# A change to a kernel

A Trainium2 kernel in raw Bass. Each change is traced through the code before it is run; then its result is given, and at the end why.

## The inputs

From the reference program:

~~~python
D_MODEL = 2048
BATCH = 1
SEQ = 512
DEPTH = 1
DEC_BATCH = 8
DEC_SEQ = 4
PAST_LEN = 4096
PAGE_SIZE = 128
HEAD_DIM = 64
ATT_WIDTH = D_MODEL // 4
ATT_HEADS = ATT_WIDTH // HEAD_DIM
ATT_KV_HEADS = ATT_HEADS // 4
ATT_GROUP = ATT_HEADS // ATT_KV_HEADS
ATT_KV_WIDTH = ATT_KV_HEADS * HEAD_DIM
WINDOW = 128
N_BUCKETS = 32
MAX_DISTANCE = 128
POOL_WIDTH = D_MODEL // 4
POOL_WINDOWS = (2, 4, 8, 16)
POOL_GROUPS = len(POOL_WINDOWS)
POOL_GROUP_DIM = POOL_WIDTH // POOL_GROUPS
POOL_BUF = max(POOL_WINDOWS) - 1
GLA_HEADS = 4
GLA_VALUE_WIDTH = D_MODEL // 2
GLA_KEY_WIDTH = GLA_VALUE_WIDTH // 2
GLA_DK = GLA_KEY_WIDTH // GLA_HEADS
GLA_DV = GLA_VALUE_WIDTH // GLA_HEADS
GLA_GATE_RANK = 16
GLA_GATE_TAU = 16.0
GLA_CHUNK = 32
MIX_WIDTH = ATT_WIDTH + POOL_WIDTH + GLA_VALUE_WIDTH
IN_SPLITS = (ATT_WIDTH, ATT_KV_WIDTH, ATT_KV_WIDTH, POOL_WIDTH,
             GLA_KEY_WIDTH, GLA_KEY_WIDTH, GLA_VALUE_WIDTH, GLA_VALUE_WIDTH)
N_MOD = 6
EPS = 1e-6
def setup_inputs(seed: int = 0) -> dict:
    key = jax.random.key(seed)
    ks = jax.random.split(key, 24)
    f32 = jnp.float32
    def nrm(k, shape, s=1.0):
        return jax.random.normal(k, shape, f32) * s
    lb = min(WINDOW, PAST_LEN)
    return {
        'x_prompt': nrm(ks[0], (BATCH, SEQ, D_MODEL)),
        'x_sample': nrm(ks[1], (DEC_BATCH, DEC_SEQ, D_MODEL)),
        'cache_win_k': nrm(ks[2], (DEPTH, DEC_BATCH, lb, ATT_KV_HEADS, HEAD_DIM)),
        'cache_win_v': nrm(ks[3], (DEPTH, DEC_BATCH, lb, ATT_KV_HEADS, HEAD_DIM)),
        'state_pool': nrm(ks[4], (DEPTH, DEC_BATCH, POOL_BUF, POOL_WIDTH)),
        'state_gla': nrm(ks[5], (DEPTH, DEC_BATCH, GLA_HEADS, GLA_DK, GLA_DV), 4.0),
        'c_prompt': nrm(ks[6], (BATCH, D_MODEL)),
        'c_sample': nrm(ks[7], (DEC_BATCH, D_MODEL)),
        'w_ada': nrm(ks[8], (DEPTH, D_MODEL, N_MOD * D_MODEL), 0.5 * D_MODEL ** -0.5),
        'b_ada': nrm(ks[9], (DEPTH, N_MOD * D_MODEL), 0.02),
        'g_mix': 1.0 + nrm(ks[10], (DEPTH, D_MODEL), 0.05),
        'g_ffn': 1.0 + nrm(ks[11], (DEPTH, D_MODEL), 0.05),
        'w_in': nrm(ks[12], (DEPTH, D_MODEL, IN_WIDTH), D_MODEL ** -0.5),
        'w_out': nrm(ks[13], (DEPTH, MIX_WIDTH, D_MODEL), MIX_WIDTH ** -0.5),
        'rel_bias': nrm(ks[14], (N_BUCKETS, ATT_HEADS), 0.5),
        'sinks': nrm(ks[15], (DEPTH, ATT_HEADS)),
        'w_pool': nrm(ks[16], (DEPTH, POOL_GROUPS, POOL_GROUP_DIM, POOL_GROUP_DIM), POOL_GROUP_DIM ** -0.5),
        'pool_scale': 1.0 + nrm(ks[17], (DEPTH, POOL_WIDTH), 0.1),
        'w_a2': nrm(ks[18], (DEPTH, GLA_GATE_RANK, GLA_KEY_WIDTH), GLA_GATE_RANK ** -0.5),
        'b_a2': nrm(ks[19], (DEPTH, GLA_KEY_WIDTH), 0.1),
        'g_gla': 1.0 + nrm(ks[20], (DEPTH, GLA_VALUE_WIDTH), 0.05),
        'w_gu': nrm(ks[21], (DEPTH, D_MODEL, 2 * D_FF), D_MODEL ** -0.5),
        'w_down': nrm(ks[22], (DEPTH, D_FF, D_MODEL), D_FF ** -0.5),
        'g_final': 1.0 + nrm(ks[23], (D_MODEL,), 0.05),
    }
def setup_inputs(seed=0):
    import zlib
    import numpy as np
    out = dict(_drawn_inputs(seed))
    spreads = {}
    factors = {'g_ffn': 4.081, 'rel_bias': 4.451, 'sinks': 23.727, 'pool_scale': 4.315, 'g_gla': 8.0}
    for name, (base, spread) in spreads.items():
        noise = np.random.default_rng([zlib.crc32(name.encode()), seed]).standard_normal(out[name].shape)
        drawn = base * np.exp(spread * noise) if base else spread * noise
        out[name] = __import__('jax').numpy.asarray(drawn.astype(out[name].dtype))
    for name, factor in factors.items():
        out[name] = (out[name] * factor).astype(out[name].dtype)
    return out
~~~

## The kernel

This version passes the check below. Parts that the changes do not touch are left out, as marked.

~~~python
from contextlib import ExitStack
import numpy as np
import concourse.bass as bass
from concourse import mybir
F32 = mybir.dt.float32
F32R = mybir.dt.float32r
I32 = mybir.dt.int32
ALU = mybir.AluOpType
ACT = mybir.ActivationFunctionType
AX_X = mybir.AxisListType.X
P = 128
D = 2048
KT = D // P
SEQ, DEC_B, DEC_T = 512, 8, 4
HPT, HST = SEQ // 2, DEC_B * DEC_T // 2
HT = HPT + HST
NT = 2 * HT
WIN, HD, KVH, GRP = 128, 64, 2, 4
NB = SEQ // WIN
BUF = 15
GH, DK, DV = 4, 128, 256
# ... lines 22 to 28 stand in the diff
FC = 4
NFC = FT // FC
EPS = 1e-6
NEG = -1e30
NSEQ = 1 + DEC_B * DEC_T
LO_AT = 32
HU = 1024
POOL_COLS = 384
ADA_V = 8
V_W = 8 * ADA_V
W_V = {n: V_W + 2 * x + (ADA_V - 2) * sum(b < x for b in (4, 7))
       for x, n in enumerate(("k", "v", "q0", "q1", "block0", "q2", "q3", "block1", "ga"))}
V_U, V_U_STEP = W_V["ga"] + 2, 4 + ADA_V
V_HEAD, V_HEAD_STEP = V_U + 2 * V_U_STEP, 2 * 6 + 3 * ADA_V
HEAD_V = dict(gq=0, gk=2, block0=4, gv0=12, gv1=14, block1=16, gg0=24, gg1=26, block2=28)
V_OUT = V_HEAD + 4 * V_HEAD_STEP
V_FFN = V_OUT + 2 * KT
V_CHUNK = 2 * 2 * FC + KT * FC // 8
V_END = V_FFN + V_CHUNK * NFC
LEAD = 3
V_ALL = V_END + LEAD
RAW = 6
HIS = 4
AS, HB, CP = 4, 256, 32
W_TILES = ("k", "v", "q0", "q1", "q2", "q3", "ga")
HEAD_TILES = ("gq", "gk", "gv0", "gv1", "gg0", "gg1")
# ... lines 55 to 68 left out
def pcol(b, n=WIN):
    per = HPT // n
    return b % per * n + b // per * (HPT + 2 * HST)
# ... lines 72 to 96 left out
    out, at = {}, 0
# ... lines 98 to 142 left out
def build(nc, ins, outs):
    with ExitStack() as ctx:
        program(nc, ctx, ins, outs)
def program(nc, ctx, ins, outs):
# ... lines 147 to 149 left out
    def sb(name, shape, dt=F32, at=None):
        n = int(np.prod(shape[1:])) * 4
        if at is None:
            at = spot[0]
            spot[0] = (at + n + 31) // 32 * 32
        return nc.alloc_sbuf_tensor_at(name, shape, dt, offset=at)
# ... lines 156 to 182 left out
    VTK = sb("VTK", [P, NB + 1, P])
# ... lines 184 to 209 left out
    STD = sb("STD", [P, 32])
    UO = sb("UO", [P, 4, BUF])
    mk_at = spot[0]
    MK = sb("MK", [P, MSK_N])
    attn_end = spot[0]
    spot[0] = k_at
    GQ = sb("GQ", [P, NT])
    GK = sb("GK", [P, NT])
    KDT = sb("KDT", [P, NB + 1, P])
    spot[0] = d_at
    v_at = spot[0]
    GV = [sb(f"GV{i}", [P, NT]) for i in range(2)]
    GG = [sb(f"GG{i}", [P, NT], at=v_at + i * tile_b) for i in range(2)]
    GVT = sb("GVT", [P, NB + 1, DV])
    gb_at = spot[0]
    GB = sb("GB", [P, NT])
    GT = sb("GT", [P, NT])
    OT = sb("OT", [P, NB, DV], at=gb_at)
    EB = sb("EB", [P, NT])
    en_at = spot[0]
    EN = sb("EN", [P, NT])
    ED = sb("ED", [P, NT])
    KDM = sb("KDM", [32, DEC_B, P], at=en_at)
    QDM = sb("QDM", [P, DEC_B, 32])
# ... lines 234 to 239 stand in the diff
    ATD = sb("ATD", [32, 32])
    HP = sb("HP", [P, HP_N])
    gla_end = spot[0]
    x1_at = (nc.sbuf_usable_end - KT * tile_b) // 32 * 32
    X1 = sb("X1", [P, KT, NT], at=x1_at)
    assert max(attn_end, gla_end, end0) <= nc.sbuf_usable_end, (attn_end, gla_end, end0, nc.sbuf_usable_end)
    half_b = HT * 4
    part_b = KT // 2 * half_b
    HS = sb("HS", [P, 7, 2, KT // 2, HT], F32R, at=hs_at)
    hs_end = hs_at + 14 * part_b
    spot[0] = hs_at + 10 * part_b
    QX = [sb(f"QX{i}", [P, NT]) for i in range(2)]
    AC = sb("AC", [P, NT])
    RN = sb("RN", [P, NT])
    RNF = sb("RNF", [P, NT], at=hs_at)
    GR = [sb(f"GR{i}", [P, 4, HU], at=at) for i, at in enumerate((ar_at, wh_at))]
    dead_at = mod_at + 2 * KT * NSEQ * 4
    dead_end = cn_at + 4 * CST["ones"][0]
    WO = [[sb(f"WO{i}{part}", [P, HU], F32R, at=at) for part, at in enumerate(pair)]
          for i, pair in enumerate(((k_at, k_at + 4 * HU), (dead_at + 4 * HU, dead_at), (hs_end, dead_at + 8 * HU)))]
    WX, WY = ([sb(f"{n}{part}", [P, HU], F32R, at=at + 4 * HU * part) for part in range(2)]
              for n, at in (("WX", hs_at + 11 * part_b), ("WY", hs_at + 6 * part_b)))
    PLAIN_W = ((WO[0], WX, WY, WO[2]), (WO[0], WX, WO[1], WO[2]))
    W16, W167 = (sb(n, [P, HT], at=hs_end + 4 * HU + i * half_b) for i, n in enumerate(("W16", "W167")))
# ... lines 264 to 278 left out
    SQ = sb("SQ", [P, 2, 7, HT], F32R)
    assert spot[0] <= nc.sbuf_usable_end
    XD = nc.dram_tensor("x1_kept", (P, KT, NT), F32).ap()
    XQ = nc.dram_tensor("act_parts", (7, P, 2, 2 * NFC, HT), F32).ap()
    PJ = ctx.enter_context(nc.psum_tensor("PJ", [P, 4, 512], F32))
    PS = ctx.enter_context(nc.psum_tensor("PS", [P, 4, 512], F32))
    def prm(name):
        a, b = PRM[name]
        return PR[:, a:b]
    def cst(name):
        a, b = CST[name]
        return CN[:, a:b]
    ident, ones = cst("ident"), cst("ones")
    eps = cst("eps")
    def halves(ap):
        return ap.rearrange("p (a n) -> p a n", a=2)
    def pair(ap, stride, n):
        return bass.AP(ap.tensor, ap.offset, [ap.ap[0], [stride, 2], [1, n]], runtime_checks=ap.runtime_checks,
                       dep_tracking_offset=ap.dep_tracking_offset)
    def prompt(ap):
        return pair(ap, HPT + 2 * HST, HPT)
    def decode(ap):
        return ap[:, HPT:HPT + 2 * HST]
    def bank_prompt(ps):
# ... lines 303 to 308 stand in the diff
        "small_in x_in cs_zero csil neg_sinks "
        "hi lo used "
        "ada_used ada_rows ada_t mod_done mod_scaled "
        "xsq acc sum_done rms rstd nrm nrm_aff nrm_dec h_hi h_lo "
        "masks_in cache_in bias_kept bias_done qs_zero up_zero kv_out v_t v_tok "
        "dec_q_packed dec_scores dec_logits dec_max dec_shift dec_exp dec_sink_exp dec_recip dec_probs dec_turned "
        "dec_by_key dec_values dec_stored "
        "att_scores att_logits att_max att_shift att_exp att_sink_exp att_recip att_probs att_turned att_by_key "
        "att_values att_stored "
        "u_step ue_out pool_mm pool_done "
        "gla_zero head_in state_in gate_mm gate_x gate_abs gate_exp gate_ln log_gate gate_sums to_last exp_b "
        "exp_minus_b exp_to_last "
        "q_decayed q_by_seq k_to_last k_decayed k_turned k_by_token k_by_seq a_mm a_masked gv_turned gv_by_token "
        "chunk_mm state_up out_mm seq_mm seq_up dec_out_mm "
        "out_sq norm_rms norm_r out_scaled_a out_scaled_d out_turned mixed s_out state_out "
        "x1_tmp x1_done x1_acc x1_sq x1_out x1_out_a x1_out_b half_done "
        "hs_hi hs_lo x1_turned "
        "p_hi p_lo p_used combined w_hi w_lo w_used copied c11_read gate_b sums taken "
        "t_made af_hi af_lo parts_out "
        "table fin y_out").split()
    S = {n: ctx.enter_context(nc.semaphore(n)) for n in names}
    raw = [ctx.enter_context(nc.semaphore(f"raw{i}")) for i in range(RAW)]
    ada_in = [ctx.enter_context(nc.semaphore(f"ada_in{i}")) for i in range(AS)]
    group_in = [ctx.enter_context(nc.semaphore(f"group_in{i}")) for i in range(2)]
# ... lines 333 to 359 left out
    def columns(a):
        pro = slice(HST, HST + HPT) if a else slice(0, HPT)
        dec = slice(0, HST) if a else slice(HPT, HT)
# ... lines 363 to 367 left out
    def _(sp):
# ... lines 369 to 409 left out
        def load_group(s):
            if s == 0:
                sp.wait_ge(S["ada_used"], ADA_V * A_FIRST + AS * N_HB)
            elif s == 1:
                sp.wait_ge(S["used"], T_FFN)
            elif s < 4:
# ... lines 416 to 434 left out
        for k in range(KT):
            sp.wait_ge(S["fin"], k + 1)
            sp.dma_start(outs["yT"][:, k, :], X1[:, k, :]).then_inc(S["y_out"], 16)
        sp.wait_ge(S["y_out"], 16 * KT)
    @block.gpsimd
    def _(g):
        g.memset(CS[:, :, :], 0.0).then_inc(S["cs_zero"], 1)
        g.wait_ge(S["xsq"], 2)
        g.tensor_tensor(AC0[:, :], QX0[0][:, :], QX0[1][:, :], ALU.add).then_inc(S["acc"], 1)
        for k in range(2, KT):
            g.wait_ge(S["xsq"], k + 1)
            g.wait_ge(S["acc"], k - 1)
            g.tensor_tensor(AC0[:, :], AC0[:, :], QX0[k % 4][:, :], ALU.add).then_inc(S["acc"], 1)
        for k in range(KT):
# ... lines 449 to 455 left out
            g.tensor_tensor(td, td, MOD[:, k, 1:NSEQ], ALU.add).then_inc(S["nrm_dec"], 1)
# ... lines 457 to 476 left out
        for kv in range(KVH):
            g.tensor_tensor(SBT[:, kv], SBT[:, kv], mask("neg_dec").rearrange("p (g n) -> p g n", g=2), ALU.add)\
                .then_inc(S["bias_done"], 1)
        g.tensor_tensor(BT[:, :, :], BT[:, :, :], mask("neg").unsqueeze(1).broadcast_to([P, 8, 256]), ALU.add)\
            .then_inc(S["bias_done"], 1)
        g.wait_ge(S["bias_done"], 3)
        g.dma_start(HP[:, :], ins["head_params"][0]).then_inc(S["head_in"], 16)
        g.memset(ATT[:, :, :], 0.0).then_inc(S["gla_zero"], 1)
# ... lines 485 to 487 left out
        for n, t in enumerate((KTT, VTT)):
            g.dma_start(outs["kv_prompt"][n], t[:, pcol(NB - 1):pcol(NB - 1) + WIN]).then_inc(S["kv_out"], 16)
            g.dma_start(outs["kv_dec"][n], decode(t[:, :])).then_inc(S["kv_out"], 16)
        g.wait_ge(S["cache_in"], 96)
        g.dma_start(outs["k_past"], KC[:, :, DEC_T:WIN]).then_inc(S["kv_out"], 16)
        g.dma_start(outs["v_past"], VC[DEC_T:WIN, :, :]).then_inc(S["kv_out"], 16)
        step = 0
        for q in range(4):
# ... lines 496 to 498 left out
            for i in range(q + 1):
# ... lines 500 to 502 left out
                g.tensor_tensor(WA[i % 2][:, lo:], cur[:, lo:], cur[:, lo - n:16 + SEQ - n], ALU.add)\
                    .then_inc(S["u_step"], 1)
                g.tensor_tensor(WE[i % 2][:, :, lo - 1:], cur_e[:, :, lo - 1:],
                                cur_e[:, :, lo - 1 - n:BUF + DEC_T - n], ALU.add).then_inc(S["u_step"], 1)
# ... lines 507 to 512 left out
            g.tensor_scalar(cur[:, 32:], cur[:, 32:], 1.0 / (2 << q), None, ALU.mult).then_inc(S["u_step"], 1)
            g.tensor_scalar(cur_e[:, :, BUF:], cur_e[:, :, BUF:], 1.0 / (2 << q), None, ALU.mult)\
                .then_inc(S["u_step"], 1)
            step += 3
            g.wait_ge(S["u_step"], step)
            g.tensor_tensor(prompt(MIX[:, 4 + q, :]), cur[:, 16:].rearrange("p (a n) -> p a n", a=2),
                            UP[:, 16:].rearrange("p (a n) -> p a n", a=2), ALU.subtract).then_inc(S["u_step"], 1)
            for a in range(2):
                g.tensor_tensor(MIX[:, 4 + q, scol(4 * a):scol(4 * a) + HST].rearrange("p (b t) -> p b t", t=DEC_T),
                                cur_e[:, 4 * a:4 * a + 4, BUF:], UE[:, q, 4 * a:4 * a + 4, BUF:], ALU.subtract)\
                    .then_inc(S["u_step"], 1)
            g.tensor_copy(UO[:, q, :], UP[:, 16 + SEQ - BUF:]).then_inc(S["u_step"], 1)
            step += 4
        assert step == sum(U_STEPS)
        g.wait_ge(S["u_step"], step)
        for q in range(4):
            g.dma_start(outs["pool_dec"][:, q], UE[:, q, :, DEC_T:]).then_inc(S["ue_out"], 16)
        g.dma_start(outs["pool_prompt"], UO[:, :, :]).then_inc(S["ue_out"], 16)
        g.wait_ge(S["att_stored"], NB)
        g.wait_ge(S["kv_out"], 16 * 6)
        g.wait_ge(S["ue_out"], 80)
        g.memset(VR[:, :, :], 0.0).then_inc(S["gla_zero"], 1)
        for h in range(GH):
            if h:
                g.dma_start(HP[:, :], ins["head_params"][h]).then_inc(S["head_in"], 16)
# ... lines 538 to 544 stand in the diff
            g.wait_ge(S["mixed"], 2 * (h + 1))
        for k in range(0, KT, 4):
            g.dma_start(X1[:, k:k + 4, :], ins["xT"][:, k:k + 4, :]).then_inc(x1_in[k // 4], 16)
        def add_square(r, k, acc, square):
            g.wait_ge(S["x1_sq"], r * X1_STEPS + k + 1)
            g.wait_ge(S["x1_acc"], r * X1_SUMS + k + 1)
            g.tensor_tensor(acc[:, :], acc[:, :], square[:, :], ALU.add).then_inc(S["x1_acc"], 1)
        g.wait_ge(S["h_lo"], 2 * KT)
        g.memset(AC[:, :], 0.0).then_inc(S["x1_acc"], 1)
        for k in range(KT - 2):
            add_square(0, k, AC, QX[k % 2])
        g.wait_ge(S["mod_scaled"], 5)
        for b in range(4):
            kh, a = b % 2, b // 2
            td = X1[:, 8 * kh:8 * kh + 8, HT * a + columns(a)[1].start:HT * a + columns(a)[1].stop]
            seqs = slice(1 + HST * a, 1 + HST * a + HST)
            g.wait_ge(S["nrm"], KT + 2 * b + 2)
            g.tensor_tensor(td, td, MOD[:, 8 * kh:8 * kh + 8, seqs], ALU.mult).then_inc(S["nrm_dec"], 1)
            g.wait_ge(S["nrm_dec"], 2 * KT + 2 * b + 1)
            g.tensor_tensor(td, td, MOD[:, 2 * KT + 8 * kh:2 * KT + 8 * kh + 8, seqs], ALU.add)\
                .then_inc(S["nrm_dec"], 1)
        def load_parts(s, i, v):
            if i == 0:
                g.wait_ge(S["parts_out"], 64 * min(v + 1, NFC))
# ... lines 569 to 606 left out
    def _(a):
# ... lines 608 to 617 left out
        def rows(step, pair):
# ... lines 619 to 633 left out
        for b in range(A_FIRST):
# ... lines 635 to 651 left out
            rows(b, b % 2)
# ... lines 653 to 659 left out
        for n, name in enumerate(W_TILES[2:]):
            m, v = At(M_W[name]), At(T_W[name])
            hi(v + LEAD)
            if name == "q0":
                a.wait_ge(S["v_t"], 1)
                a.activation(VTK[:, 0:NB, :], PS[:, 0, :].rearrange("p (b d) -> p b d", b=NB), ACT.Copy)\
                    .then_inc(S["v_tok"], 1)
                a.wait_ge(S["v_t"], 2)
                a.activation(VTK[0:32, NB, :], PS[0:32, 1, 0:P], ACT.Copy).then_inc(S["v_tok"], 1)
            if name != "ga":
                rows(A_FIRST + n, (m + 1).mod(2))
# ... lines 671 to 695 left out
        for q in range(4):
            k0 = 1 if q == 0 else 0
            for n in range(4):
# ... lines 699 to 707 left out
                else:
                    if n == 1:
                        rows(A_FIRST + 4 + q, (m + 1).mod(2))
# ... lines 711 to 728 left out
        for h in range(GH):
            def head_rows(name):
                rows(hb_in_head(h, name), (at(h, name)[0] + 1).mod(2))
            def by_token(e):
                a.wait_ge(S["gv_turned"], 4 * h + 2 * e + 1)
                a.activation(GVT[:, 0:NB, P * e:P * e + P], PS[:, 0, :].rearrange("p (b d) -> p b d", b=NB),
                             ACT.Copy).then_inc(S["gv_by_token"], 1)
                a.wait_ge(S["gv_turned"], 4 * h + 2 * e + 2)
                a.activation(GVT[0:32, NB, P * e:P * e + P], PS[0:32, 1, 0:P], ACT.Copy).then_inc(S["gv_by_token"], 1)
# ... lines 738 to 741 left out
            a.wait_ge(S["att_stored"], NB)
            a.wait_ge(S["kv_out"], 16 * 6)
            evacuate(m, v + 1, GQ[:, :])
# ... lines 745 to 757 left out
            a.activation(EB[:, :], GT[:, :], ACT.Exp, scale=1.0 / TAU).then_inc(S["exp_b"], 1)
# ... lines 759 to 765 left out
            a.activation(KDT[:, 0:NB, :], PS[:, 0, :].rearrange("p (b d) -> p b d", b=NB), ACT.Copy)\
                .then_inc(S["k_by_token"], 1)
            a.wait_ge(S["k_turned"], 2 * h + 2)
            a.activation(KDT[0:32, NB, :], PS[0:32, 1, 0:P], ACT.Copy).then_inc(S["k_by_token"], 1)
# ... lines 770 to 778 left out
            m, v = at(h, "gg0")
            hi(v + LEAD)
            by_token(1)
            head_rows("gg0")
            hi(v + (1 + LEAD))
            evacuate(m, v + 1, GG[0][:, :], ACT.Silu)
            m, v = at(h, "gg1")
# ... lines 786 to 788 left out
            for b in range(NB):
                a.activation(OT[:, b, :], o_block(b), ACT.Square, accum_out=VR[:, 0, b:b + 1])\
                    .then_inc(S["out_sq"], 1)
            head_rows("gg1")
            hi(v + (1 + LEAD))
            a.wait_ge(S["dec_out_mm"], h + 1)
            a.activation(OTD[:, :], PS[0:32, 3, 0:DV], ACT.Square, accum_out=VR[0:32, 0, NB:NB + 1])\
                .then_inc(S["out_sq"], 1)
            a.wait_ge(S["out_sq"], (NB + 1) * (h + 1))
            a.activation(VR[:, 1, :], VR[:, 0, :], ACT.Sqrt, bias=eps, scale=1.0 / DV).then_inc(S["norm_rms"], 1)
            a.wait_ge(S["norm_r"], h + 1)
            for b in range(NB // 2):
                a.activation(OT[:, b, :], o_block(b), ACT.Copy, scale=VR[:, 2, b:b + 1]).then_inc(S["out_scaled_a"], 1)
            a.activation(OTD[:, :], PS[0:32, 3, 0:DV], ACT.Copy, scale=VR[0:32, 2, NB:NB + 1])\
# ... lines 803 to 833 left out
        def slot(s, i):
# ... lines 835 to 841 left out
            elif i == 2:
# ... lines 843 to 845 left out
            elif i == 3 and s < FT:
# ... lines 847 to 849 left out
            elif i == 6 and s < FT:
# ... lines 851 to 854 left out
        def parts_hi(p, n):
# ... lines 856 to 860 left out
            elif n == 1:
# ... lines 862 to 884 left out
        def plain_hi(s, j):
# ... lines 886 to 890 left out
            elif j >= 2:
# ... lines 892 to 933 left out
        for s in range(PLAIN, STEPS):
            u = s - (STEPS - DOWN)
            for i in range(7):
# ... lines 937 to 943 left out
                if 3 <= s <= FT and s % 4 in (0, 3):
# ... lines 945 to 948 left out
                    elif i == 3:
# ... lines 950 to 960 left out
    def _(d):
# ... lines 962 to 967 left out
        def mod_part(step, pair):
# ... lines 969 to 972 left out
            d.tensor_tensor(MOD[:, t:t + n, :], PJ[:, 2 * pair + 1, 0:n * NSEQ].rearrange("p (f s) -> p f s", f=n),
                            PR[:, at:at + n].unsqueeze(2).broadcast_to([P, n, NSEQ]), ALU.add).then_inc(S["mod_done"], 1)
        def scale_by(step, gain, first, n, k):
            d.wait_ge(S["mod_done"], step + 1)
            mod = MOD[:, first:first + n, :]
            d.scalar_tensor_tensor(out=mod, in0=mod, scalar=1.0,
                                   in1=prm(gain)[:, k:k + n].unsqueeze(2).broadcast_to([P, n, NSEQ]),
                                   op0=ALU.add, op1=ALU.mult).then_inc(S["mod_scaled"], 1)
        def nrm_x(k):
            d.tensor_tensor(MIX[:, k, :], MIX[:, k, :], RN0[:, :], ALU.mult).then_inc(S["nrm"], 1)
        def h_aff(k):
# ... lines 984 to 987 left out
            d.tensor_scalar(prompt(TM0[k % 4][:, :]), prompt(MIX[:, k, :]), MOD[:, KT + k, 0:1], MOD[:, k, 0:1],
                            ALU.mult, ALU.add).then_inc(S["nrm_aff"], 1)
# ... lines 990 to 1022 left out
        for n, name in enumerate(W_TILES[2:]):
            m, v = At(M_W[name]), At(T_W[name])
            lo(v + LEAD)
            if name == "ga":
# ... lines 1027 to 1033 left out
                for kv in range(KVH):
                    d.wait_ge(S["dec_scores"], kv + 1)
                    d.scalar_tensor_tensor(out=LS[:, kv].rearrange("p g n -> p (g n)"), in0=PS[:, kv, 0:320],
                                           scalar=HD ** -0.5, in1=SBT[:, kv].rearrange("p g n -> p (g n)"),
                                           op0=ALU.mult, op1=ALU.add).then_inc(S["dec_logits"], 1)
# ... lines 1039 to 1049 left out
                d.tensor_tensor(STD[:, 20:24], STD[:, 8:12], STD[:, 16:20], ALU.add).then_inc(S["dec_recip"], 1)
# ... lines 1051 to 1064 left out
        def normalise(job, k0):
# ... lines 1066 to 1068 left out
            d.tensor_tensor(st[:, 10:12], st[:, 4:6], st[:, 6:8], ALU.add).then_inc(S["att_recip"], 1)
# ... lines 1070 to 1076 left out
        for q in range(4):
            k0 = 1 if q == 0 else 0
            for n in range(4):
# ... lines 1080 to 1085 left out
                d.scalar_tensor_tensor(out=lg, in0=PS[:, n % 2, :].rearrange("p (j k) -> p j k", j=2)[:, :, 128 * k0:],
                                       scalar=HD ** -0.5, in1=BT[:, head:head + 2, 128 * k0:],
                                       op0=ALU.mult, op1=ALU.add).then_inc(S["att_logits"], 1)
# ... lines 1089 to 1102 left out
            d.wait_ge(S["att_values"], 4 * q + 4)
            d.tensor_copy(MIX[:, 0:4, pcol(q):pcol(q) + WIN], PS[:, 3, :].rearrange("p (j c) -> p j c", j=4))\
                .then_inc(S["att_stored"], 1)
            m, v = m + 1, v + 2
        def at(h, name):
            x = HEAD_TILES.index(name)
            return At(M_HEAD + 6 * h + x), At(T_HEAD + 12 * h + 2 * x)
        def mix_head(h):
            d.wait_ge(S["out_turned"], h + 1)
            for e in range(2):
                tile = MIX[:, 8 + 2 * h + e, :]
                g = HP_AT["g_gla"][0] + e
                gain = HP[:, g:g + 1]
                m = at(h, f"gg{e}")[0]
                d.wait_ge(freed[m.mod(2)], left(m))
                d.scalar_tensor_tensor(out=prompt(tile), in0=PS[:, e, :].rearrange("p (a n) -> p a n", a=2),
                                       scalar=gain, in1=prompt(GG[e][:, :]), op0=ALU.mult, op1=ALU.mult)
                d.scalar_tensor_tensor(out=decode(tile), in0=PS[:, 2, 32 * e:32 * e + 32], scalar=gain,
                                       in1=decode(GG[e][:, :]), op0=ALU.mult, op1=ALU.mult)\
                    .then_inc(S["mixed"], 1)
        for h in range(GH):
            def head_mod(name):
                mod_part(hb_in_head(h, name), (at(h, name)[0] + 1).mod(2))
            def update(c):
# ... lines 1127 to 1139 stand in the diff
            if h:
                mix_head(h - 1)
            lo(v + (1 + LEAD))
            head_mod("gq")
            v = at(h, "gk")[1]
            lo(v + LEAD)
            d.wait_ge(S["gate_mm"], h + 1)
            d.tensor_scalar(halves(GB[:, :]), PS[:, 0:2, 0:HT], HP[:, HP_AT["b_a2"][0]:HP_AT["b_a2"][1]], None,
                            ALU.add).then_inc(S["gate_x"], 1)
            d.wait_ge(S["gate_x"], h + 1)
            d.scalar_tensor_tensor(out=GT[:, :], in0=GB[:, :], scalar=-1.0, in1=GB[:, :], op0=ALU.mult,
                                   op1=ALU.max).then_inc(S["gate_abs"], 1)
            d.wait_ge(S["gate_ln"], h + 1)
            d.scalar_tensor_tensor(out=GB[:, :], in0=GB[:, :], scalar=0.0, in1=GT[:, :], op0=ALU.min,
                                   op1=ALU.subtract).then_inc(S["log_gate"], 1)
            d.wait_ge(S["log_gate"], h + 1)
            d.tensor_tensor_scan(GT[:, :], cst("chunk_reset"), GB[:, :], 0.0, ALU.mult, ALU.add)\
                .then_inc(S["gate_sums"], 1)
            d.wait_ge(S["gate_sums"], h + 1)
            b = prompt(GT[:, :]).rearrange("p a (c t) -> p a c t", t=CH)
            d.tensor_tensor(prompt(ED[:, :]).rearrange("p a (c t) -> p a c t", t=CH),
                            b[:, :, :, CH - 1:CH].broadcast_to([P, 2, HPT // CH, CH]), b, ALU.subtract)\
                .then_inc(S["to_last"], 1)
            b = decode(GT[:, :]).rearrange("p (s t) -> p s t", t=DEC_T)
# ... lines 1164 to 1169 left out
            d.scalar_tensor_tensor(out=GQ[:, :], in0=GQ[:, :], scalar=DK ** -0.5, in1=EB[:, :], op0=ALU.mult,
# ... lines 1171 to 1173 left out
            d.tensor_tensor(QDM[:, :, :], decode(GQ[:, :]).unsqueeze(1).broadcast_to([P, DEC_B, 32]),
# ... lines 1175 to 1178 left out
            m = at(h, "gk")[0]
            d.wait_ge(S["exp_to_last"], h + 1)
            d.wait_ge(freed[m.mod(2)], left(m))
            d.tensor_tensor(ED[:, :], ED[:, :], GK[:, :], ALU.mult).then_inc(S["k_to_last"], 1)
            d.wait_ge(S["k_to_last"], h + 1)
            d.wait_ge(S["exp_minus_b"], h + 1)
            d.tensor_tensor(GK[:, :], GK[:, :], EN[:, :], ALU.mult).then_inc(S["k_decayed"], 1)
            lo(v + LEAD)
            lo(v + (1 + LEAD))
            d.wait_ge(S["k_decayed"], h + 1)
            d.wait_ge(S["a_mm"], 2 * h + 2)
            d.wait_ge(S["k_by_token"], 2 * h + 2)
            d.tensor_tensor(KDM[:, :, :], KDT[0:32, NB, :].unsqueeze(1).broadcast_to([32, DEC_B, P]),
                            cst("dec_rows")[0:32, :].unsqueeze(2).broadcast_to([32, DEC_B, P]), ALU.mult)\
                .then_inc(S["k_by_seq"], 1)
            d.wait_ge(S["gla_zero"], 2)
            d.copy_predicated(ATT[:, :, :], cst("chunk_mask").bitcast(I32).unsqueeze(1).broadcast_to([P, NB, P]),
                              PS[:, 2, :].rearrange("p (b t) -> p b t", b=NB)).then_inc(S["a_masked"], 1)
            d.copy_predicated(ATD[:, :], cst("dec_mask")[0:32, :].bitcast(I32), PS[0:32, 3, 0:32])\
                .then_inc(S["a_masked"], 1)
            head_mod("gv0")
            v = at(h, "gv1")[1]
            lo(v + LEAD)
            lo(v + (1 + LEAD))
# ... lines 1203 to 1217 stand in the diff
                    lo(v + (1 + LEAD))
                if b == 5:
                    head_mod("gg1")
                last = scol(b) + DEC_T - 1
                d.wait_ge(S["seq_mm"], DEC_B * h + b + 1)
                d.scalar_tensor_tensor(out=SD[:, b, :], in0=SD[:, b, :], scalar=EB[:, last:last + 1],
                                       in1=PS[:, 2, 0:DV], op0=ALU.mult, op1=ALU.add)\
                    .then_inc(S["seq_up"], 1)
            d.wait_ge(S["norm_rms"], h + 1)
            d.reciprocal(VR[:, 2, :], VR[:, 1, :]).then_inc(S["norm_r"], 1)
            d.wait_ge(S["norm_r"], h + 1)
            for b in range(NB // 2, NB):
                d.tensor_scalar(OT[:, b, :], o_block(b), VR[:, 2, b:b + 1], None, ALU.mult)\
                    .then_inc(S["out_scaled_d"], 1)
        scale_by(A_FIRST + N_HB - 1, "g_ffn", 0, KT, 0)
        for k in range(KT):
            if k == 6:
                mix_head(GH - 1)
            d.wait_ge(S["h_hi"], KT + k + 1)
            d.tensor_tensor(HL[:, k, :], MIX[:, k, :], HH[:, k, :].bitcast(F32), ALU.subtract)\
                .then_inc(S["h_lo"], 1)
        def residual(m, k):
            tile = X1[:, k, :]
            gate = 3 * KT + k
# ... lines 1242 to 1245 left out
            d.scalar_tensor_tensor(out=prompt(tile), in0=bank_prompt(banks(m)), scalar=MOD[:, gate, 0:1],
                                   in1=prompt(tile), op0=ALU.mult, op1=ALU.add).then_inc(freed[m.mod(2)], 1)
            d.wait_ge(S["x1_tmp"], k + 1)
            d.tensor_tensor(decode(tile), decode(tile), SC[:, :], ALU.add).then_inc(S["x1_done"], 1)
# ... lines 1250 to 1263 left out
        def half_residual(k, w):
            last, gate, n = k - (KT - 2), 3 * KT + k, KT - 2 + 2 * w + k - (KT - 2)
            pro, dec = columns(w)
            src, x = PJ[:, 2 * At(M_OUT + k).mod(2) + w, 0:HT], X1[:, k, HT * w:HT * w + HT]
            if w:
                d.wait_ge(S["used"], T_FFN - 2 + 2 * last)
            else:
                d.wait_ge(S["half_done"], last + 1)
# ... lines 1272 to 1274 left out
            d.scalar_tensor_tensor(out=x[:, pro], in0=src[:, pro], scalar=MOD[:, gate, 0:1], in1=x[:, pro],
                                   op0=ALU.mult, op1=ALU.add)
            d.wait_ge(S["x1_tmp"], n + 1)
            d.tensor_tensor(x[:, dec], x[:, dec], SC[:, 0:HST], ALU.add).then_inc(S["x1_done"], 1)
# ... lines 1279 to 1282 left out
        def combine(s, n):
            a11, a21, a12, a22 = (weight_part(s, x) for x in ((0, 1, 2, 3) if s < FT else (0, 2, 1, 3)))
            if n == 0:
                d.wait_ge(group_in[s % 2], groups_in(s))
                d.tensor_tensor(a21, a21, a22, ALU.add).then_inc(S["combined"], 1)
            elif n == 1:
# ... lines 1289 to 1291 left out
            elif n == 2:
# ... lines 1293 to 1298 left out
        def add_part(src, dst, out):
            d.tensor_tensor(out[:, :], dst[:, :], src, ALU.add).then_inc(S["sums"], 1)
        def into_x1(s, n, src, row, a):
# ... lines 1302 to 1304 left out
            dec, pro = (slice(0, HST), slice(HST, HT)) if a else (slice(HPT, HT), slice(0, HPT))
# ... lines 1306 to 1311 left out
            mm = d.scalar_tensor_tensor(out=x[:, pro], in0=src[:, pro], scalar=MOD[:, KT + t, 0:1], in1=x[:, pro],
                                        op0=ALU.mult, op1=ALU.add)
            if n == 0:
                mm.then_inc(S["c11_read"], 1)
            elif n > 1:
                mm.then_inc(S["taken"], 1)
            d.wait_ge(S["x1_tmp"], tmp + 1)
            d.tensor_tensor(x[:, dec], x[:, dec], SC[:, 0:HST], ALU.add).then_inc(S["x1_done"], 1)
# ... lines 1320 to 1329 left out
        def slot(s, i):
# ... lines 1331 to 1333 left out
            elif i == 3 and s >= FT:
                d.wait_ge(S["w_used"], nth(s, 3))
                into_x1(s, 0, x[:, 0, 0:HT], 0, 0)
            elif i == 4:
# ... lines 1338 to 1340 left out
            elif i == 5:
# ... lines 1342 to 1347 left out
            elif i == 6:
# ... lines 1349 to 1361 left out
            elif i == 5 and s + 1 < STEPS:
# ... lines 1363 to 1365 left out
        def turn_parts(p, n):
# ... lines 1367 to 1375 left out
            elif n == 1:
                d.wait_ge(S["t_made"], 4 * p + 3)
                d.tensor_tensor(t4, b21, t2, ALU.subtract).then_inc(S["t_made"], 1)
            elif n == 2:
# ... lines 1380 to 1474 left out
    def _(e):
# ... lines 1476 to 1512 left out
        def joined(*sides):
            out = {}
            for s in sides:
                for k, jobs in s.items():
                    out.setdefault(k, []).extend(jobs)
# ... lines 1518 to 1568 left out
        def v_by_token():
            e.wait_ge(freed[M_W["v"] % 2], left(At(M_W["v"])))
            e.wait_ge(S["rms"], 1)
            for b in range(NB):
                mm = e.transpose(PS[:, 0, WIN * b:WIN * b + WIN], VTT[:, pcol(b):pcol(b) + WIN], ident)
            mm.then_inc(S["v_t"], 1)
            e.transpose(PS[0:32, 1, 0:P], decode(VTT[:, :]), ident).then_inc(S["v_t"], 1)
        def dec_scores():
# ... lines 1577 to 1579 left out
            for kv in range(KVH):
                rows = slice(HD * kv, HD * kv + HD)
                for b in range(DEC_B):
                    out = PS[32 * (b % 4):32 * (b % 4) + 32, kv, 160 * (b // 4):160 * (b // 4) + 160]
                    e.matmul(out[:, 0:WIN], QS[rows, b, :], KC[rows, b, :], start=True, stop=True)
                    mm = e.matmul(out[:, WIN:160], QS[rows, b, :], decode(KTT[rows, :]), start=True, stop=True)
# ... lines 1586 to 1594 left out
        def dec_values():
            e.wait_ge(S["dec_by_key"], 2)
            for kv in range(KVH):
                rows = slice(HD * kv, HD * kv + HD)
                for b in range(DEC_B):
                    n, r = 2 * kv + b // 4, 32 * (b % 4)
                    out = PS[rows, 0, 16 * b:16 * b + 16]
                    e.matmul(out, VC[:, b, rows], PT[0][:, n, r:r + 16], start=True, stop=False)
                    mm = e.matmul(out, VTK[0:32, NB, rows], PTN[:, n, r:r + 16], start=False, stop=True)
            mm.then_inc(S["dec_values"], 1)
        project_two(At(0), At(0), 0, A_FIRST)
        jobs = {"q0": {4: [v_by_token]}, "ga": {4: [dec_scores], 10: [dec_turn], 13: [dec_values]}}
        for n, name in enumerate(W_TILES[2:]):
            m, side = At(M_W[name]), jobs.get(name, {})
# ... lines 1609 to 1612 left out
        def scores(q, pair):
# ... lines 1614 to 1618 left out
            for j in range(2):
                for kb in range(1 if q == 0 else 0, 2):
                    keys, at = pcol(q - 1 + kb), 256 * j + WIN * kb
                    for kv in range(KVH):
                        rows = slice(HD * kv, HD * kv + HD)
                        mm = e.matmul(PS[:, kv, at:at + WIN], MIX[rows, 2 * pair + j, pcol(q):pcol(q) + WIN],
                                      KTT[rows, keys:keys + WIN], start=True, stop=True)
# ... lines 1626 to 1637 left out
        def values(q, pair):
# ... lines 1639 to 1642 left out
            for j in range(2):
                for kb in range(k0, 2):
                    for kv in range(KVH):
                        rows = slice(HD * kv, HD * kv + HD)
                        mm = e.matmul(PS[rows, 3, WIN * (2 * pair + j):WIN * (2 * pair + j) + WIN],
                                      VTK[:, q - 1 + kb, rows], PT[kv][:, 2 * j + kb, :], start=(kb == k0),
# ... lines 1649 to 1662 left out
        def o_turn(h):
# ... lines 1664 to 1666 left out
            for x in range(2):
                for b in range(NB):
# ... lines 1669 to 1671 left out
        for h in range(GH):
            def gates():
                e.wait_ge(S["head_in"], 16 * (h + 1))
# ... lines 1675 to 1681 left out
            def pool_group():
                e.wait_ge(S["att_stored"], NB)
# ... lines 1684 to 1689 left out
            def k_by_token():
                e.wait_ge(S["k_to_last"], h + 1)
                for b in range(NB):
                    mm = e.transpose(PS[:, 0, P * b:P * b + P], ED[:, pcol(b):pcol(b) + P], ident)
                mm.then_inc(S["k_turned"], 1)
                e.transpose(PS[0:32, 1, 0:P], decode(ED[:, :]), ident).then_inc(S["k_turned"], 1)
            def inside():
                e.wait_ge(S["q_decayed"], h + 1)
                e.wait_ge(S["k_decayed"], h + 1)
                e.wait_ge(S["pool_done"], h + 1)
                for b in range(NB):
                    mm = e.matmul(PS[:, 2, P * b:P * b + P], GK[:, pcol(b):pcol(b) + P], GQ[:, pcol(b):pcol(b) + P],
                                  start=True, stop=True)
                mm.then_inc(S["a_mm"], 1)
                e.matmul(PS[0:32, 3, 0:32], decode(GK[:, :]), decode(GQ[:, :]), start=True, stop=True)\
                    .then_inc(S["a_mm"], 1)
            def v_turn(x):
                m = at(h, f"gv{x}")[0]
                e.wait_ge(freed[m.mod(2)], left(m))
                if x == 0:
                    e.wait_ge(S["k_by_token"], 2 * h + 2)
                else:
                    e.wait_ge(S["gv_by_token"], 4 * h + 2)
                for b in range(NB):
# ... lines 1714 to 1738 stand in the diff
                if b == 0:
                    e.wait_ge(S["state_up"], NCH * (h + 1))
                    e.wait_ge(S["state_in"], 16 * (h + 1))
                    e.wait_ge(S["k_by_seq"], h + 1)
                    e.wait_ge(S["q_by_seq"], h + 1)
                mm = e.matmul(out, QDM[:, b, :], SD[:, b, :], start=(b == 0), stop=(b == DEC_B - 1))
                if b == 0:
                    e.matmul(out, ATD[:, :], GVT[0:32, NB, :], start=False, stop=False)
                if b == DEC_B - 1:
                    mm.then_inc(S["dec_out_mm"], 1)
                if b:
                    e.wait_ge(S["seq_up"], DEC_B * h + b)
                e.matmul(PS[:, 2, 0:DV], KDM[:, b, :], GVT[0:32, NB, :], start=True, stop=True)\
                    .then_inc(S["seq_mm"], 1)
            def spread(k, f, ns):
                return {k + j: [lambda c=c: f(c)] for j, c in enumerate(ns)}
            def beside(name, k_half, k_turn, *sides):
                b = hb_in_head(h, name)
                m, v = at(h, name)
                project(m, v, joined(*sides, ada_beside(m, b, k_half, k_turn)), b)
            beside("gq", 6, 11, {4: [lambda: o_turn(h - 1)]} if h else {})
# ... lines 1760 to 1767 stand in the diff
        def sum_half(w):
            e.wait_ge(S["x1_acc"], X1_SUMS)
            e.wait_ge(S["x1_sq"], KT + 2 * w)
            for n, x in enumerate((AC, QX[0], QX[1])):
                mm = e.matmul(PJ[:, 2 * w, 0:HT], ones, x[:, HT * w:HT * w + HT], start=(n == 0), stop=(n == 2))
            mm.then_inc(S["sum_done"], 1)
        def last_two():
            m, v = At(M_OUT + KT - 2), At(T_OUT + 2 * (KT - 2))
            for t in range(2):
                e.wait_ge(freed[(m + t).mod(2)], left(m + t, 0))
            for w in range(2):
                for t in range(2):
                    for k in range(KT):
                        at = v + (2 * t + k // 8)
                        if w == 0 and k % 8 == 0:
                            e.wait_ge(S["lo"], at.val(1))
                        if w == 1 and t == 0 and k == 8:
                            sum_half(0)
                        wh, wl = (x[:, P * (k % 8):P * (k % 8) + P] for x in (WH[at.mod(HIS)], WL[at.mod(RAW)]))
                        for n, (x, y) in enumerate(((wh, HH), (wh, HL), (wl, HH))):
                            mm = e.matmul(PJ[:, 2 * (m + t).mod(2) + w, 0:HT], x, y[:, k, HT * w:HT * w + HT],
                                          start=(k == 0 and n == 0), stop=(k == KT - 1 and n == 2))
                        if w and k % 8 == 7:
                            mm.then_inc(S["used"], 1)
# ... lines 1792 to 1794 left out
        def plain_product(s, j):
# ... lines 1796 to 1800 left out
            for k in range(KT // 2):
# ... lines 1802 to 1806 left out
                for x, (part, y) in enumerate(((0, 0), (0, 1), (1, 0))):
                    mm = e.matmul((PS, PJ)[s][:, PLAIN_BANK[j], 0:HT], w[part], HS[:, PLAIN_HS[PLAIN_B[j]], y, k, :],
                                  start=j in (0, 1, 4, 5) and k == 0 and x == 0,
                                  stop=j in (2, 3, 6, 7) and k == KT // 2 - 1 and x == 2, skip_group_check=True)
# ... lines 1811 to 1814 left out
        def product(s, i):
# ... lines 1816 to 1820 left out
            elif i in (1, 3, 6):
# ... lines 1822 to 1826 left out
            first, last = chunks(s)
            if s == FT or s > FT and last > chunks(s - 1)[1]:
                e.wait_ge(quarter_in[i], 16 * last)
# ... lines 1830 to 1833 left out
            for k in range(tiles):
                w = [WO[n % 3][part][:, P * k:P * k + P] for part in range(2)]
                for x, (part, y) in enumerate(((0, 0), (0, 1), (1, 0))):
                    mm = e.matmul(out, w[part], HS[:, HS_AT[QUARTER[i]], y, (2 * first + k) % (KT // 2), :], start=OPENS[i] and k == 0 and x == 0,
                                  stop=k == tiles - 1 and x == 2, skip_group_check=True)
# ... lines 1839 to 1858 left out
def weight_stream(w_ada, w_in, w_out, w_gu, w_down):
# ... lines 1860 to 1876 left out
    at = np.cumsum([0, 512, 128, 128, 512, 512, 512, 1024, 1024, RANK])
# ... lines 1878 to 1886 left out
    for h in range(GH):
        for n, w in (("gq", gq[:, P * h:P * h + P]), ("gk", gk[:, P * h:P * h + P]), ("gv0", gv[:, DV * h:DV * h + DV]),
                     ("gg0", gg[:, DV * h:DV * h + DV])):
# ... lines 1890 to 1901 left out
def constants():
# ... lines 1903 to 1915 left out
    for b in range(NCH):
        reset[:, pcol(b, CH)] = 0
# ... lines 1918 to 1921 left out
    put("chunk_mask", ((s[:, None] // CH == s[None] // CH) & (s[:, None] <= s[None])).astype(np.float32))
# ... lines 1923 to 1934 left out
    row = np.arange(P)
# ... lines 1936 to 1949 left out
    row = np.arange(P)
# ... lines 1951 to 1955 left out
def kernel(x_prompt, x_sample, cache_win_k, cache_win_v, state_pool, state_gla, c_prompt, c_sample,
# ... lines 1957 to 1961 left out
    row = np.arange(P)
# ... lines 1963 to 1967 left out
    for h in range(GH):
# ... lines 1969 to 1971 left out
        hp[:, 2 * P:] = vectors(b_a2[0][P * h:P * h + P], g_gla[0][DV * h:DV * h + DV], pool_scale[0][P * h:P * h + P])
# ... lines 1973 to 1984 left out
    shapes = {
        "yT": (P, KT, NT), "kv_prompt": (2, P, WIN), "kv_dec": (2, P, DEC_B * DEC_T), "k_past": (P, DEC_B, WIN - DEC_T),
        "v_past": (WIN - DEC_T, DEC_B, P), "pool_prompt": (P, 4, BUF), "pool_dec": (P, 4, DEC_B, BUF),
        "gla_prompt": (GH, P, DV), "gla_dec": (GH, P, DEC_B, DV),
# ... lines 1989 to 1991 left out
    outs = {n: nc.dram_tensor(f"out_{n}", s, F32, kind="ExternalOutput").ap() for n, s in shapes.items()}
    build(nc, ins, outs)
# ... lines 1994 to 2003 left out
    return (y[None], y_dec.reshape(DEC_B, DEC_T, D), kp, vp, pp, o["gla_prompt"][None, None],
            k_dec, v_dec, pd, o["gla_dec"].transpose(2, 0, 1, 3)[None])
~~~

## The check

Each version is built for the chip and then run in the instruction-level simulator with its race detector on. The run must end, and the outputs must be finite and agree with the reference within bounds. A version can fail by a data race, a semaphore race, a deadlock, NaN or inf, wrong values, a read of memory that it has not written, or a refusal by the build. The simulator fills memory that was never written with NaN and refuses most reads of bytes that still belong to an earlier tile. The race detector takes semaphore waits and drains, with what follows from them, as order. Queue order serves between TensorE's matmuls and transposes, except in the row-tile case below; on another engine it does not order a compute instruction's write after an earlier compute instruction's read, whatever the distance. It also counts as data races, when nothing orders them, two engines on one PSUM bank and 32-partition quadrant, reads included; two matmuls from different row tiles of one tiling mode into one bank and quadrant; and two Pool instructions in which different Q7 cores both read or both write the same 16 partitions, the cores being counted from each operand's start partition. A wait on an engine's compute instruction covers its earlier compute instructions. Most reads of SBUF or PSUM bytes last written under another tensor's name are refused, padding included.

## Change 1, to the kernel above

~~~diff
--- before.py
+++ after.py
@@ -22,7 +22,7 @@
 RANK = 16
 CH = 32
 NCH = SEQ // CH
-GG0_CHUNKS = 11
+STATES = 5
 TAU = 16.0
 DFF = 5632
 FT = DFF // P
@@ -234,6 +234,7 @@
     OTD = sb("OTD", [32, DV])
     VR = sb("VR", [P, 3, NB + 1])
     SS = [sb(f"SS{i}", [P, DV]) for i in range(2)]
+    SS += [sb(f"SS{i + 2}", [P, DV], at=gb_at + 4 * DV * i) for i in range(STATES - 2)]
     SD = sb("SD", [P, DEC_B, DV])
     assert spot[0] >= mk_at
     ATT = sb("ATT", [P, NB, P])
@@ -303,6 +304,8 @@
         return pair(ps, 512 + HST, HPT)
     def o_block(b):
         return PS[:, b // 2, DV * (b % 2):DV * (b % 2) + DV]
+    def chunk_up(c):
+        return PS[:, 2 + c % 2, 0:DV]
     def bank_decode(ps):
         return pair(ps[:, 0, HPT:], 512 - HPT, HST)
     names = (
@@ -538,7 +541,7 @@
             g.dma_start(SD[:, :, :], ins["gla_state"][h]).then_inc(S["state_in"], 16)
             g.wait_ge(S["state_up"], NCH * (h + 1))
             g.wait_ge(S["seq_up"], DEC_B * (h + 1))
-            g.dma_start(outs["gla_prompt"][h], SS[0][:, :]).then_inc(S["s_out"], 16)
+            g.dma_start(outs["gla_prompt"][h], SS[NCH % STATES][:, :]).then_inc(S["s_out"], 16)
             g.dma_start(outs["gla_dec"][h], SD[:, :, :]).then_inc(S["state_out"], 16)
             g.wait_ge(S["s_out"], 16 * (h + 1))
             g.wait_ge(S["state_out"], 16 * (h + 1))
@@ -1127,13 +1130,12 @@
                 last = pcol(c, CH) + CH - 1
                 d.wait_ge(S["chunk_mm"], NCH * h + c + 1)
                 if c == 0:
-                    d.tensor_copy(SS[1][:, :], PS[:, 2, 0:DV]).then_inc(S["state_up"], 1)
+                    d.wait_ge(S["head_in"], 16 * (h + 1))
+                    d.tensor_copy(SS[1][:, :], chunk_up(c)).then_inc(S["state_up"], 1)
                     return
-                if c == 1:
-                    d.wait_ge(S["head_in"], 16 * (h + 1))
                 d.wait_ge(S["state_up"], NCH * h + c)
-                d.scalar_tensor_tensor(out=SS[(c + 1) % 2][:, :], in0=SS[c % 2][:, :], scalar=EB[:, last:last + 1],
-                                       in1=PS[:, 2 + c % 2, 0:DV], op0=ALU.mult, op1=ALU.add)\
+                d.scalar_tensor_tensor(out=SS[(c + 1) % STATES][:, :], in0=SS[c % STATES][:, :],
+                                       scalar=EB[:, last:last + 1], in1=chunk_up(c), op0=ALU.mult, op1=ALU.add)\
                     .then_inc(S["state_up"], 1)
             v = at(h, "gq")[1]
             lo(v + LEAD)
@@ -1203,15 +1205,15 @@
             head_mod("gv1")
             v = at(h, "gg0")[1]
             lo(v + LEAD)
-            for c in range(GG0_CHUNKS):
-                if c == 6:
+            for c in range(12):
+                if c == 4:
                     lo(v + (1 + LEAD))
-                if c == 7:
+                if c == 8:
                     head_mod("gg0")
                 update(c)
             v = at(h, "gg1")[1]
             lo(v + LEAD)
-            for c in range(GG0_CHUNKS, NCH):
+            for c in range(12, NCH):
                 update(c)
             for b in range(DEC_B):
                 if b == 4:
@@ -1714,25 +1716,28 @@
                     mm = e.transpose(PS[:, 0, P * b:P * b + P], GV[x][:, pcol(b):pcol(b) + P], ident)
                 mm.then_inc(S["gv_turned"], 1)
                 e.transpose(PS[0:32, 1, 0:P], decode(GV[x][:, :]), ident).then_inc(S["gv_turned"], 1)
-            def chunk(c):
-                b, rows = c // 4, slice(CH * (c % 4), CH * (c % 4) + CH)
-                if c == 0:
+            def pair_up(n):
+                b = n // 2
+                if n == 0:
                     e.wait_ge(S["gv_by_token"], 4 * h + 4)
                     e.wait_ge(S["a_masked"], 2 * h + 2)
-                elif c == 1:
-                    pass
                 else:
-                    e.wait_ge(S["state_up"], NCH * h + c - 1)
-                e.matmul(PS[:, 2 + c % 2, 0:DV], KDT[rows, b, :], GVT[rows, b, :], start=True, stop=True)\
-                    .then_inc(S["chunk_mm"], 1)
-                if c % 4 == 0:
+                    e.wait_ge(S["state_up"], NCH * h + 2 * n)
+                for c in (2 * n, 2 * n + 1):
+                    rows = slice(CH * (c % 4), CH * (c % 4) + CH)
+                    e.matmul(chunk_up(c), KDT[rows, b, :], GVT[rows, b, :], start=True, stop=True)\
+                        .then_inc(S["chunk_mm"], 1)
+                if n % 2 == 0:
                     e.matmul(o_block(b), ATT[:, b, :], GVT[:, b, :], start=True, stop=False, skip_group_check=True)
-                if c:
-                    e.wait_ge(S["state_up"], NCH * h + c)
-                    at = pcol(c, CH)
-                    mm = e.matmul(o_block(b)[rows, :], GQ[:, at:at + CH], SS[c % 2][:, :],
-                                  start=False, stop=True, skip_group_check=True)
-                if c == NCH - 1:
+            def block_out(b):
+                e.wait_ge(S["state_up"], NCH * h + 4 * b + 3)
+                for j in range(4):
+                    c, rows = 4 * b + j, slice(CH * j, CH * j + CH)
+                    if c:
+                        at = pcol(c, CH)
+                        mm = e.matmul(o_block(b)[rows, :], GQ[:, at:at + CH], SS[c % STATES][:, :],
+                                      start=False, stop=True, skip_group_check=True)
+                if b == NB - 1:
                     mm.then_inc(S["out_mm"], 1)
             def sequence(b):
                 out = PS[0:32, 3, 0:DV]
@@ -1760,8 +1765,12 @@
             beside("gk", 4, 10, {2: [gates], 5: [pool_group]})
             beside("gv0", 6, 12, {4: [k_by_token], 9: [inside]})
             beside("gv1", 6, 11, {4: [lambda: v_turn(0)]})
-            beside("gg0", 4, 10, {3: [lambda: v_turn(1)]}, spread(5, chunk, range(GG0_CHUNKS)))
-            beside("gg1", 5, 10, spread(0, chunk, range(GG0_CHUNKS, NCH)), spread(6, sequence, range(DEC_B)))
+            def chunks_of(k, n):
+                jobs = [lambda: pair_up(n)]
+                return {k: [lambda: block_out(n // 2 - 1)] + jobs if n and n % 2 == 0 else jobs}
+            beside("gg0", 4, 10, {3: [lambda: v_turn(1)]}, *[chunks_of(5 + 2 * n, n) for n in range(6)])
+            beside("gg1", 5, 10, chunks_of(1, 6), chunks_of(3, 7), {5: [lambda: block_out(NB - 1)]},
+                   spread(6, sequence, range(DEC_B)))
         project_two(At(M_OUT), At(T_OUT), KT, A_FIRST + N_HB, {4: [lambda: o_turn(GH - 1)]})
         for k in range(2, KT - 2):
             project(At(M_OUT + k), At(T_OUT + 2 * k))
~~~

### Trace

1. The hunks in order.
 - Hunk 1: constant `GG0_CHUNKS = 11` is replaced by `STATES = 5`.
 - Hunk 2: SS2, SS3 and SS4, 1024 bytes each, are placed at gb_at, over GB, GT and OT.
 - Hunk 3: `chunk_up(c)` names PS bank 2 + c % 2.
 - Hunk 4: the `gla_prompt` DMA reads `SS[NCH % STATES]`.
 - Hunk 5: `update` rotates through five states, and the head_in wait moves from c = 1 to c = 0.
 - Hunk 6: the DVE split becomes 12 and 4 updates, with `lo` at c = 4 and `head_mod("gg0")` at c = 8.
 - Hunk 7: `chunk` becomes `pair_up(n)` plus `block_out(b)`.
 - Hunk 8: job slots in gg0 are 5, 7, ..., 15; in gg1 they are 1, 3 and 5, with sequences from 6.

2. Space and extent. HT = 272 and NT = 544, so GB and GT take 2176 bytes each, a multiple of 32. GB + GT covers 4352 bytes, OT covers 4096, and SS2..SS4 cover 3072. SS2 lies on OT block 0, SS3 on block 1 and SS4 on block 2. EB starts beyond at 4352. Nothing is allocated from `spot`, and no range is claimed that OT did not already claim. `gb_at` and `STATES` exist before the `SS +=` line.

3. State numbering. update(c) makes state c+1 in SS[(c+1) % 5] and raises state_up to 16h+c+1.
 - c = 0 writes SS[1].
 - c = 1 reads SS[1] and writes SS[2].
 - c = 4 reads SS[4] and writes SS[0].
 - c = 9 reads SS[4] and writes SS[0].
 - c = 15 reads SS[0] and writes SS[1].
 The output DMA reads SS[16 % 5] = SS[1], the final state. State 0 is never read, because `if c:` skips it and update(0) copies. Values agree.

4. Could a state be overwritten before PE reads it? update(c) destroys state c-4, which belongs to block c//4 - 1. update(c) waits chunk_mm 16h+c+1, whose matmul sits in pair_up(c//2). `chunks_of` puts `block_out(n // 2 - 1)` ahead of pair_up(n) for even n.
 - c = 4 destroys no used state; chunk 4 follows block_out(0).
 - c = 7 destroys state 3; chunk 7 is in pair_up(3), after block_out(0).
 - c = 8 destroys state 4; chunk 8 is in pair_up(4), after block_out(1).
 - c = 15 destroys state 11; chunk 15 is in pair_up(7), after block_out(2).
 A wait on a PE instruction covers its earlier ones. DVE's own read in update(c-4) is covered by `d.wait_ge(S["state_up"], NCH * h + c)`. This closes.

5. Are the states ready for block_out? block_out(b) waits 16h+4b+3, and state 4b+3 is exactly that count. For b = 3 it waits 15 and reads SS[2], SS[3], SS[4], SS[0]. update(15) may run beside it, reading SS[0] and writing SS[1], so there is no overlap.

6. Overlay with GB/GT in the same head. The first overlay write is update(1). Before it DVE has waited gate_sums (the scan's read of GB), exp_minus_b and exp_to_last. The last needs the ED value built from GT. The ACT read of GT for EB precedes the decay of GQ by EB; the exact wait there is in omitted lines, but `exp_b` feeds the GQ multiply. Nothing printed reads GB or GT afterwards in the head.

7. Overlay with OT. ACT writes OT[:, b, :] by Square, after GV/GG work, and its wait is in omitted lines 786-788; `out_mm` is the semaphore made for it. out_mm comes from block_out(3), after all PE reads of SS2..SS4, and that block waited for state_up 16h+15, so updates 12 to 14, the last DVE readers of SS2..SS4, are complete. update(15) touches only SS[0] and SS[1]. Could OT of head h-1 still be read by PE when GB is rewritten? `mix_head(h - 1)` waits out_turned, ahead of the gate writes. Name tracking also closes: GB and GT are written in full before being read, each overlay state is written in full before its read, and OT is written by Square and then by the scaled copies.

8. SS[1] across heads. The DMA of head h reads SS[1], and Pool waits s_out before the next trip issues the HP load. update(0) of the next head now waits head_in 16(h+2), which that load raises. The write follows the read. Leaving the wait at c = 1 would have exposed this; it has moved. SS[0] of the next head is written at c = 4, after chunk_mm and state_up waits.

9. PSUM banks. Chunk 2n goes to bank 2 and chunk 2n+1 to bank 3. pair_up(n) waits state_up 16h+2n, so both previous reads are over; for n = 5 this is 10. Row tiles: chunks 0 and 1 use rows 0..31 and 32..63, now adjacent on the queue, but in different banks. Chunk 2 into bank 2 comes after update(0). Bank 3 is likewise separated by update(1). The pair_up(0) wait on a_masked releases banks 2 and 3, and gv_by_token 4h+4 releases banks 0 and 1. The sequence matmuls wait state_up 16(h+1).

10. Could chunk_mm be met by the later matmul first? The Trainium skill's TensorE page states that MATMULs start and end in program order, also when packed over row tiles. Count 16h+2n+1 therefore means chunk 2n.

11. Accumulation bits. `start=True` on o_block(1) clears bank 0's bits. By the Trainium skill's PSUM page this would ruin a group still open in that bank. block_out(0) precedes pair_up(2), so block 0 is finished. Blocks 2 and 3 in bank 1 have the same order: block_out(2), then pair_up(6). Each block_out matmul adds on 32 partitions whose bits the ATT matmul set. The four outputs are different column tiles, with K = 128.

12. Deadlock in gg0. PE slots: 5 pair 0, 7 pair 1, 9 block 0 and pair 2, 11 pair 3, 13 block 1 and pair 4, 15 pair 5. DVE does updates 0..3 before `lo(v + 4)`. That lo depends on hi(v + 4), whose WH slot (HIS = 4) needs tile v used, at k = 7. PE reaches k = 7 needing state_up 2, and k = 9 needing 4, all issued before the lo. ACT's rows come before hi(v + 4); the turn is at k = 10. PE passes k = 10 without later updates. Slot 11 needs 6, obtainable once lo passes. `head_mod("gg0")` precedes update(8) and needs the turn at k = 10; slot 13 needs only 8. Slot 15 needs 10, and pair 4 at 13 feeds updates 8 and 9. No cycle.

13. Deadlock in gg1. `lo(v + LEAD)` follows update(11) and depends on the end of gg0. PE slot 1 needs 11 and 12, already given before that lo. Slot 3 needs 14, slot 5 needs 15, fed by pairs 6 and 7. The ADA half job is also at 5; the joined order puts block_out(3) first. sequence(0) at 6 waits 16(h+1), and update(15) needs only pair 7. DVE's `lo` at b = 4 is unchanged relative to the sequences.

14. Python details. `chunks_of` binds n as an argument, so its lambdas do not share a loop variable. `mm` is set in block_out(3) before use. Whether omitted lines use `GG0_CHUNKS` is not printed; every printed use is replaced.

15. Weighing. The riskiest access is the overlay of SS2..SS4 on OT. It is closed by block_out(3) waiting 16h+15 before out_mm. The second, SS[1] against the output DMA, is closed by the moved head_in wait. No fault follows from the printed lines, so the forecast is a pass.

Verdict before the run: it passes the check (chance of passing: 86 in 100).

### Result

The version passed the check. It also gave the right result on a Trainium2 chip.

## Why change 1 passed

A near version failed with a data race:

~~~text
PsumBankConflict: PSUM bank conflict (core 0): PE WRITE(PS) and the earlier PE WRITE(PS) both use PSUM bank 6, partitions 0-31, and nothing orders them: the earlier instruction is PE instruction #2140 and engine PE is only synchronized with PE instructions through #2111. PSUM collision: two Tensor Engine matmuls from different row tiles (stationary operands at SBUF partitions 0 and 32, tiling mode 32x128) write the same PSUM bank quadrant (partitions 0-127 and 0-127) without ordering. The PE array runs different row tiles of one tiling mode concurrently; on trn2 this is NRT error 1004 (PSUM_COLLISION) at 4 or more fp32 columns per matmul and silently wrong sums at 1-2 columns.
[cut]
~~~

From that version to this one (the hunks that bear on the fault; one other is left out):

~~~diff
--- before.py
+++ after.py
@@ -306,5 +306,5 @@
         return PS[:, b // 2, DV * (b % 2):DV * (b % 2) + DV]
     def chunk_up(c):
-        return PS[:, 2 + c % 4 // 2, DV * (c % 2):DV * (c % 2) + DV]
+        return PS[:, 2 + c % 2, 0:DV]
     def bank_decode(ps):
         return pair(ps[:, 0, HPT:], 512 - HPT, HST)
@@ -1717,15 +1717,17 @@
                 mm.then_inc(S["gv_turned"], 1)
                 e.transpose(PS[0:32, 1, 0:P], decode(GV[x][:, :]), ident).then_inc(S["gv_turned"], 1)
-            def block_up(b):
-                if b == 0:
+            def pair_up(n):
+                b = n // 2
+                if n == 0:
                     e.wait_ge(S["gv_by_token"], 4 * h + 4)
                     e.wait_ge(S["a_masked"], 2 * h + 2)
                 else:
-                    e.wait_ge(S["state_up"], NCH * h + 4 * b)
-                for j in range(4):
-                    rows = slice(CH * j, CH * j + CH)
-                    e.matmul(chunk_up(4 * b + j), KDT[rows, b, :], GVT[rows, b, :], start=True, stop=True)\
+                    e.wait_ge(S["state_up"], NCH * h + 2 * n)
+                for c in (2 * n, 2 * n + 1):
+                    rows = slice(CH * (c % 4), CH * (c % 4) + CH)
+                    e.matmul(chunk_up(c), KDT[rows, b, :], GVT[rows, b, :], start=True, stop=True)\
                         .then_inc(S["chunk_mm"], 1)
-                e.matmul(o_block(b), ATT[:, b, :], GVT[:, b, :], start=True, stop=False, skip_group_check=True)
+                if n % 2 == 0:
+                    e.matmul(o_block(b), ATT[:, b, :], GVT[:, b, :], start=True, stop=False, skip_group_check=True)
             def block_out(b):
                 e.wait_ge(S["state_up"], NCH * h + 4 * b + 3)
~~~

The easiest place to break was the PSUM target of neighbouring chunk matmuls. `KDT[rows, b, :]` starts at partition 0, 32, 64 or 96, so consecutive chunks are different row tiles.

In the near version, `2 + c % 4 // 2` put chunks 0 and 1 (likely the reported pair) in columns 0..255 and 256..511 of PS bank 2, with no wait between them. PJ holds four banks before PS, so this is bank 6, matching the message's stationary partitions 0 and 32. Disjoint columns do not help. Both the message and the Trainium skill's PSUM page forbid unordered writes from different row tiles of one tiling mode to one bank and quadrant, and queue order does not serve there.

Now `PS[:, 2 + c % 2, 0:DV]` gives the two chunks of a pair different banks. The next user of each bank is two chunks later, and `e.wait_ge(S["state_up"], NCH * h + 2 * n)` stands before it. That count means DVE has evacuated both earlier chunks: 2 before chunk 2, 14 before chunk 14, plus 16h.

The state ring holds because update(c) overwrites state c-4, whose readers in `block_out(c // 4 - 1)` precede chunk c's matmul. The SS2..SS4 overlay is read for the last time before `out_mm`.

The trace in hindsight. The forecast was right. Step 9 decided it: separate banks within a pair and a state_up wait between pairs; step 4's ring count also holds.

Step 8 overstates: "Leaving the wait at c = 1 would have exposed this". PE's `gates` waits head_in 16(h+1), and DVE waits gate_mm h+1 before any update, so the order very likely already exists; the gate_mm increment is left out and that variant was not run. Step 15 repeats the reliance on the moved wait.

Steps 6, 7, 12 and 13 rest partly on omitted lines: the exp_b wait, the out_mm wait before Square, and the weight and job helpers. The pass settles those doubts for the simulator, and the chip run gave the right result.

To carry over. When several K=32 matmuls of one tiling mode from different start partitions are issued together, check that each pair without a semaphore wait or an explicit drain between them that covers the earlier one writes different PSUM banks or different 32-partition quadrants; disjoint columns in one bank and quadrant are not enough.
